# A change to a kernel

A Trainium2 kernel in raw Bass. Each change is traced through the code before it is run; then its result is given, and at the end why.

## The inputs

From the reference program:

~~~python
D_MODEL = 1024
BATCH = 1
SEQ = 256
DEPTH = 1
GRID_W = 64
CTX_LEN = 256
MLA_HEADS = 8
MLA_NOPE = 64
MLA_ROPE = 32
MLA_QK = MLA_NOPE + MLA_ROPE
MLA_V = 64
Q_LORA = 384
KV_LORA = 256
NA_HEADS = 8
NA_DIM = 64
NA_WIN_H = 8
NA_WIN_W = 16
MIX_WIDTH = MLA_HEADS * MLA_V + NA_HEADS * NA_DIM
Q_COLS = Q_LORA + NA_HEADS * NA_DIM
KV_COLS = KV_LORA + MLA_ROPE + 2 * NA_HEADS * NA_DIM
N_GROUPS = 4
EXPERTS_PER_GROUP = 4
N_EXPERTS = N_GROUPS * EXPERTS_PER_GROUP
TOP_K_IN_GROUP = 2
D_EXPERT = 512
Q_BLOCK = 128
ROPE_THETA = 10000.0
NORM_EPS = 1e-6
MASK_VALUE = -1e30
CHUNK = 64
D_MIX = D_MODEL
HEAD_DIM = 64
N_HEADS_A = 8
N_HEADS_B = 8
D_A = N_HEADS_A * HEAD_DIM
D_B = N_HEADS_B * HEAD_DIM
SG_BLOCK = 128
D_FF = 2816
CONV_W = 3
EPS = 1e-6
D_IN = 2 * D_A + 3 * D_B + N_HEADS_B
_drawn_inputs = setup_inputs
def setup_inputs(seed=0):
    out = dict(first_inputs(seed))
    for name, value in second_inputs(seed + 1).items():
        if name != "x":
            out[name + "_2"] = value
    return out
def setup_inputs(seed=0):
    import zlib
    import numpy as np
    out = dict(_drawn_inputs(seed))
    spreads = {}
    factors = {'b_mod': 2.728,
     'norm_attn_g': 8.0,
     'norm_ffn_g': 4.956,
     'q_a_norm_g': 8.0,
     'kv_a_norm_g': 8.0,
     'na_rel_bias': 4.467,
     'b_router_group': 8.0,
     'b_router_expert': 8.0,
     'norm_mix_g_2': 3.508,
     'sg_ln_g_2': 7.938,
     'norm_ffn_g_2': 11.191,
     'b_conv_2': 22.955,
     'norm_final_g_2': 21.554,
     'sg_b_2': 3.254}
    for name, (base, spread) in spreads.items():
        noise = np.random.default_rng([zlib.crc32(name.encode()), seed]).standard_normal(out[name].shape)
        drawn = base * np.exp(spread * noise) if base else spread * noise
        out[name] = __import__('jax').numpy.asarray(drawn.astype(out[name].dtype))
    for name, factor in factors.items():
        out[name] = (out[name] * factor).astype(out[name].dtype)
    return out
~~~

## The kernel

This version passes the check below. Parts that the changes do not touch are left out, as marked.

~~~python
from contextlib import ExitStack
import concourse.bass as bass
from concourse import mybir
P = 128
T = 256
D = 1024
KD = D // P
NT = T // P
H = 8
HD = 64
QK = 96
NOPE, ROPE = 64, 32
QL, KVL = 384, 256
# ... lines 14 to 25 left out
SLOTS = 6
SLOT = 4096
# ... lines 28 to 30 left out
L_QL, L_KVL, L_NAQ, L_NAK, L_NAV, L_UQ, L_UKV = range(4, 11)
# ... lines 32 to 41 left out
def slot_of(n):
    if n < L_MOE:
        return (3, 4, 5, 2,  3, 4, 5, 3, 4, 5, 3,  4, 5, 3, 4, 5, 3, 4, 5,  3, 4)[n]
    if n < L_IN2:
        return (3, 4, 5, 0, 1, 2)[(n - L_MOE) % 6]
    if n < L_UP:
        return (3, 4, 5, 2, 3,  4, 5)[n - L_IN2]
    if n < L_DOWN:
        return 2 + (n - L_UP) % 2
    return (4, 5, 3, 2, 4, 5)[n - L_DOWN]
def last_in_slot(n):
    before = [m for m in range(n) if slot_of(m) == slot_of(n)]
    return before[-1] if before else None
def landed_count(n):
    first = L_IN2 if n >= L_IN2 else 0
    return 16 * sum(1 for m in range(first, n + 1) if slot_of(m) == slot_of(n))
def columns(widths):
    at, out = 0, {}
    for name, w in widths:
        out[name] = at
        at += w
    return out, at
VEC, NVEC = columns([("c", 16), ("b_mod", 48), ("g_attn", 8), ("g_ffn", 8), ("g_qa", 3), ("g_kva", 2),
                     ("g_final", 8), ("g_mix2", 8), ("g_ffn2", 8), ("b_conv", 44), ("w_conv", 132),
# ... lines 66 to 78 stand in the diff
PROD2 = ([("va", i, "A") for i in range(2)] + [("u", i, "A") for i in range(2)] + [("q", 0, "A"), ("f", 0, "D"),
         ("k", 0, "A"), ("cq", 0, "D")] + [("nck", i, "A") for i in range(4)] + [("q", 1, "A"), ("k", 1, "A")]
         + [("v", i, "A") for i in range(2)] + [(kind, i, "A") for i in range(2, 4) for kind in ("q", "k")])
# ... lines 82 to 87 left out
def chunks(prod, loads, narrow):
    out = []
    for n, (kind, i, _e) in enumerate(prod):
        if kind in narrow:
            first, cols = narrow[kind]
            out.append((loads[kind], 0, KD, first + i * cols, cols, n))
        elif kind in loads and i == 0:
# ... lines 95 to 102 stand in the diff
CHUNK1 += [(L_OUT + m // 4, 0, KD, (m % 4) * P, P, None) for m in range(KD)]
CHUNK2 += [(L_OUT2 + m // 4, 0, KD, (m % 4) * P, P, None) for m in range(KD)]
def chunks_of(chunk, n):
# ... lines 106 to 109 left out
    return sum(1 for m in range(c) if CHUNK2[m][5] is not None and PROD2[CHUNK2[m][5]][0] in STRIPS2)
def copied(prod, n):
    e = prod[n][2]
# ... lines 113 to 118 stand in the diff
                      wr_d, w_gate, w_up, w_down, w_in2, wf_d, sgw_d, w_out2, w_up2, w_down2, gfin_d, out_d):
    with ExitStack() as ctx:
        def sb(name, shape):
            return ctx.enter_context(nc.sbuf_tensor(name, shape, F32))
        def sem(name):
            return ctx.enter_context(nc.semaphore(name))
        bank = [ctx.enter_context(nc.psum_tensor(f"bank{i}", [P, 512], F32)) for i in range(8)]
        with ExitStack() as first:
            def sb_first(name, shape):
                return first.enter_context(nc.sbuf_tensor(name, shape, F32))
            ring = sb_first("ring", [P, SLOTS, SLOT])
            mixT = sb_first("mixT", [P, KD, T])
            osb = sb_first("osb", [P, NT, D])
            big = sb_first("big", [P, 4096])
            arena = sb_first("arena", [P, 9216])
        with ExitStack() as early:
            def sb_early(name, shape):
                return early.enter_context(nc.sbuf_tensor(name, shape, F32R))
            sb_early("below_slot_2", [P, 2, SLOT])
            hT_lo = sb_early("hT_lo", [P, KD, 2 * T])
            sb_early("below_big", [P, 3 * SLOT + 2 * KD * T])
            hT_hi = sb_early("hT_hi", [P, KD, 2 * T])
        def sb_r(name, shape):
            return ctx.enter_context(nc.sbuf_tensor(name, shape, F32R))
# ... lines 143 to 152 left out
        con = sb("con", [P, NCON])
# ... lines 154 to 160 left out
        wr = sb("wr", [P, KD, 32])
        cs = sb("cs", [P, KD, 32])
        mod = sb("mod", [P, 48, 2])
# ... lines 164 to 169 left out
        posm = sb("posm", [P, 2 * NE])
        turns_f = sb("turns_f", [P, 3])
        tiny = sb("tiny", [P, 16])
# ... lines 173 to 185 stand in the diff
        logit_parts = lat[:, 512:769]
        wr_x = lat[:, 1024:1280].rearrange("p (k n) -> p k n", n=32)
        h2tok = osb
        pick_t = arena[:, 0:2048].rearrange("p (q e s) -> p q e s", q=NT, s=CAP)
        pick_w = arena[:, 2048:2304].rearrange("p (q e s) -> p q e s", q=NT, s=CAP)
        place = arena[:, 4096:6400].rearrange("p (i t) -> p i t", t=T)
        ysb = arena[:, 6400:7424]
# ... lines 193 to 195 left out
        naq = arena[:, 4096:5120].rearrange("p (i t) -> p i t", t=T)
        nak = arena[:, 5120:7168].rearrange("p (i t) -> p i t", t=2 * T)
        nav = arena[:, 7168:9216].rearrange("p (j n) -> p j n", n=512)
# ... lines 199 to 201 left out
        ug = arena[:, 4096:5120].rearrange("p (n c) -> p n c", c=512)
        vg = arena[:, 5120:6144].rearrange("p (n c) -> p n c", c=512)
        q2 = arena[:, 6144:7168].rearrange("p (i t) -> p i t", t=T)
        k2 = arena[:, 7168:8192].rearrange("p (i t) -> p i t", t=T)
        v2 = arena[:, 8192:9216].rearrange("p (n c) -> p n c", c=512)
        yconv = lat[:, 0:1024].rearrange("p (b g t) -> p b g t", b=2, t=T)
        qlat = lat[:, 0:768].rearrange("p (i t) -> p i t", t=T)
# ... lines 209 to 216 stand in the diff
        tri = con[:, CON["tri"]:CON["tri"] + P]
        upper = con[:, CON["upper"]:CON["upper"] + P]
# ... lines 219 to 227 stand in the diff
        desc = con[:, CON["desc"]:CON["desc"] + 4]
        def ptT(a, h):
            if a < 2:
                return osb[:, h % 2, :].rearrange("p (j t) -> p j t", t=T)
            return big[:, 3072 + 512 * (h % 2):3584 + 512 * (h % 2)].rearrange("p (j t) -> p j t", t=T)
        def chunk_src(chunk, c):
            load, k, nk, col, cols, _ = chunk[c]
# ... lines 235 to 237 left out
        def chunk_part(part, chunk, c):
            _, _, nk, _, cols, _ = chunk[c]
# ... lines 240 to 245 left out
        def down_half_of(d, half):
            at = (2 * (d % 2) + half) * D
# ... lines 248 to 266 left out
        normed = sem("normed")
# ... lines 268 to 270 left out
        shifted, shifted_lo = sem("shifted"), sem("shifted_lo")
        chunk_hi, chunk_lo = [sem(f"chunk_hi{i}") for i in range(2)], [sem(f"chunk_lo{i}") for i in range(2)]
        strip_read = sem("strip_read")
        prod_ready, prod_a, prod_d = sem("prod_ready"), sem("prod_a"), sem("prod_d")
        lat_sq, lat_ss, lat_var, lat_std, lat_done = (sem("lat_sq"), sem("lat_ss"), sem("lat_var"),
                                                      sem("lat_std"), sem("lat_done"))
        kr_done, kr_spread = sem("kr_done"), sem("kr_spread")
# ... lines 278 to 307 left out
        out_done = sem("out_done")
        def through(n):
            def product(prod, kind, i):
# ... lines 311 to 320 stand in the diff
                return chunk_lo[0], OUT1 + 4 * (n - L_OUT + 1)
            if n < L_OUT2:
                return chunk_lo[1], max(c for c in range(len(CHUNK2)) if CHUNK2[c][0] == n) + 1
# ... lines 324 to 337 left out
        NORM_BANK = [7, 7, 0, 7]
        NORM_STEP, SUMMED, NORMED, SQUARED = [0, 2, 3, 4], [0, None, 2, 3], [0, None, 16, 24], [None, None, 0, 8]
        TAIL = 4
# ... lines 341 to 346 stand in the diff
                prev = last_in_slot(n)
                if prev is not None and not L_MOE <= prev < L_IN2:
                    sp.wait_ge(*through(prev))
                sp.dma_start(ring[:, slot_of(n), 0:cols], src).then_inc(
                    (landed2 if n >= L_IN2 else landed)[slot_of(n)], 16)
            def w_in_part(name):
                first, width = W_IN[name]
# ... lines 354 to 360 left out
            sp.dma_start(con[:, CON_FIRST:NCON], con_d[:, CON_FIRST:NCON]).then_inc(in_rest, 16)
            issue(L_NAQ, *w_in_part("naq"))
            sp.dma_start(row[:, :], row_d.broadcast_to([P, NROW])).then_inc(in_row, 16)
            sp.dma_start(wr[:, :, :], wr_d).then_inc(in_row, 16)
# ... lines 365 to 372 left out
            def expert_loads(i, before=None):
                for j in range(6):
                    n = L_MOE + j
                    if before is None:
                        sp.wait_ge(*((proj_out, KD) if slot_of(n) < 3 else through(last_in_slot(n))))
# ... lines 378 to 380 left out
                    sp.dma_start(ring[:, slot_of(n), :], src).then_inc(landed[slot_of(n)], 16)
# ... lines 382 to 398 left out
            with sp.Fori(0, (N_UP - 1) // 2 - 1) as i:
                for e in range(2):
                    sp.wait_ge(wide_lo, i * 8 + (4 * e + 4))
                    sp.dma_start(ring[:, slot_of(L_UP + e), :], w_up2[i * 2 + (2 + e)]
                                 ).then_inc(landed2[slot_of(L_UP + e)], 16)
            issue(L_UP + N_UP - 1, w_up2[N_UP - 1])
            for n in range(N_DOWN):
                k = min(4, NP - 4 * n)
                issue(L_DOWN + n, w_down2[:, 4 * n * D:(4 * n + k) * D], k * D)
            for q in range(NT):
                for half in range(2):
                    cols = slice(half * 512, (half + 1) * 512)
                    sp.wait_ge(row_out, 2 * q + half + 1)
                    sp.dma_start(out_d[q * P:(q + 1) * P, cols], outtok[:, q, cols]).then_inc(out_done, 16)
# ... lines 413 to 420 stand in the diff
                    pool.wait_ge(kr_spread, 1)
                pool.dma_start(arena[:, 2048 * half:2048 * (half + 1)],
                               bias_d[:, 2048 * half:2048 * (half + 1)]).then_inc(in_bias, 16)
                pool.wait_ge(in_bias, 16 * (half + 1))
                b = arena[:, 2048 * half:2048 * (half + 1)].rearrange("p (a n) -> p a n", n=GRID_W)
                nc.gpsimd.tensor_tensor(b, b, namask.unsqueeze(1).broadcast_to([P, 32, GRID_W]),
# ... lines 427 to 434 left out
            pool.dma_start(wr[:, :, :], wf_d).then_inc(in_wf, 16)
            pool.wait_ge(prod2_a, copied(PROD2, at2("nck", 3))[1])
# ... lines 437 to 442 left out
            pool.dma_start(g_row, gfin_d.broadcast_to([P, D])).then_inc(in_gfin, 16)
        @block.scalar
        def _(act):
            steps = [0]
            def link(ins):
                steps[0] += 1
                ins.then_inc(astep, 1)
                act.wait_ge(astep, steps[0])
            act.dma_start(vec[:, :], vec_d).then_inc(in_vec, 16)
            act.dma_start(con[:, 0:CON_FIRST], con_d[:, 0:CON_FIRST]).then_inc(in_con, 16)
# ... lines 453 to 457 left out
            nc.scalar.activation(hT[:, :, 0:T], xT[:, :, :], ACT.Square).then_inc(squares[0], 1)
# ... lines 459 to 464 left out
            def chunk_to_hi(stage, chunk, c):
                load = chunk[c][0]
                if c == 0 or chunk[c - 1][0] != load:
                    act.wait_ge((landed2 if load >= L_IN2 else landed)[slot_of(load)], landed_count(load))
# ... lines 469 to 472 left out
            for s in range(2):
# ... lines 474 to 477 left out
                for k in range(KD):
                    act.wait_ge(normed, NORMED[0] + KD * s + k + 1)
                    nc.scalar.activation(hT_hi[:, k, s * T:(s + 1) * T], hT[:, k, s * T:(s + 1) * T], ACT.Identity,
                                         bias=mod[:, k, s:s + 1]).then_inc(shifted, 1)
            def out_of_psum(n):
                kind, i, e = PROD[n]
                src = bank[n % 4]
                act.wait_ge(prod_ready, n + 1)
                scale = 1.0
                if kind == "ql":
                    dst, src = qlat[:, i, :], src[:, 0:T]
                elif kind == "kvl":
                    dst, src = kvlat[:, i, :], src[:, :]
                elif kind == "naq":
                    dst, src, scale = naq[:, i, :], src[:, 0:T], HD ** -0.5
                elif kind == "nak":
# ... lines 494 to 503 stand in the diff
            done = 0
            for n, (kind, i, e) in enumerate(PROD):
                if n == 5:
                    act.wait_ge(prod_d, copied(PROD, 3)[1])
                    act.wait_ge(prod_a, copied(PROD, 4)[1])
# ... lines 509 to 513 left out
                for c in chunks_after(CHUNK1, n):
                    act.wait_ge(prod_ready, n + 1)
# ... lines 516 to 518 left out
            def exps(units, A, s):
# ... lines 520 to 524 left out
                nc.scalar.activation(att[:, s % 3, 0:nk * P], bank[s % 2][:, 0:nk * P], ACT.Exp,
                                     bias=nmax[:, u:u + 1], accum_out=rsum[:, u:u + 1]).then_inc(A["exped"], 1)
# ... lines 527 to 541 left out
            def mod_copy(s):
                if s % 4 == 2 and s // 4 < 8:
# ... lines 544 to 546 left out
                    nc.scalar.activation(modp2, bank[7][:, :], ACT.Copy).then_inc(mod_copied, 1)
            attention(UNITS, ATT[0], mod_copy)
            act.wait_ge(prod_ready, NAV_DONE)
# ... lines 550 to 576 left out
            for q in range(NT):
                for half in range(2):
                    nc.scalar.activation(h2tok[:, q, half * 512:(half + 1) * 512], xtok(q, half)[:, :], ACT.Identity,
                                         scale=rs[:, 4 + q:5 + q]).then_inc(tok_a, 1)
# ... lines 581 to 585 left out
            with act.Fori(0, windows) as w:
                def inputs(p):
                    act.wait_ge(gathered, p)
                    for k in range(4):
                        nc.scalar.activation(xs[:, k, :], bank[0][:, k * P:(k + 1) * P], ACT.Identity,
                                             bias=mod[:, 24 + k, 0:1], scale=A2[:, k:k + 1]).then_inc(xs_a, 1)
# ... lines 592 to 617 left out
            for k in range(KD):
                act.wait_ge(normed, NORMED[2] + k + 1)
                nc.scalar.activation(h2_hi[:, k, :], h2[:, k, :], ACT.Copy).then_inc(h2_hi_done, 1)
            def out_of_psum2(n):
# ... lines 622 to 624 left out
                if kind == "u":
                    ins = nc.scalar.activation(ug[:, i, :], src[:, :], ACT.Gelu)
                elif kind == "va":
                    ins = nc.scalar.activation(vg[:, i, :], src[:, :], ACT.Gelu)
                elif kind == "nck":
                    ins = nc.scalar.activation(nck[:, 2 * i:2 * i + 2, :].rearrange("p a t -> p (a t)"), src[:, :],
                                               ACT.Copy, scale=-1.0)
                elif kind == "v":
                    ins = nc.scalar.activation(v2[:, i, :], src[:, :], ACT.Copy)
                elif kind == "q":
                    ins = nc.scalar.activation(q2[:, i, :], src[:, 0:T], ACT.Copy, scale=HD ** -0.5)
                elif kind == "k":
                    ins = nc.scalar.activation(k2[:, i, :], src[:, 0:T], ACT.Copy)
                ins.then_inc(prod2_a, 1)
# ... lines 639 to 653 left out
            nc.scalar.activation(logit_parts[:, 0:T], bank[4][:, 0:T], ACT.Copy).then_inc(f_copied, 1)
# ... lines 655 to 662 left out
            nc.scalar.activation(small[:, 1, 0:16], small[:, 1, 0:16], ACT.Ln, bias=1.0).then_inc(f_ln, 1)
# ... lines 664 to 669 left out
            for b in range(2):
                act.wait_ge(sg_t, b + 1)
                nc.scalar.activation(mix_hi[1][:, 2 * b:2 * b + 2, :].rearrange("p a t -> p (a t)"),
                                     bank[SG_BANK[b]][:, :], ACT.Copy).then_inc(sg_a, 1)
# ... lines 674 to 685 left out
            def up_hi(j, half):
                nc.scalar.activation(granule(w_hi, j, half), up_half_of(j, half), ACT.Copy).then_inc(wide_hi, 1)
            def down_hi(d, half):
                if d % 2 == 0 and half == 0:
                    act.wait_ge(landed2[slot_of(L_DOWN + d // 2)], landed_count(L_DOWN + d // 2))
                nc.scalar.activation(w_hi[:, d % 2, half, :], down_half_of(d, half), ACT.Copy).then_inc(wide_hi, 1)
            def hidden_hi(at, b, n):
                act.wait_ge(hid_done, n)
                nc.scalar.activation(hid_hi[:, at, :], yconv[:, b, 1, :], ACT.Copy).then_inc(hid_hi_done, 1)
            def after_out2(m):
# ... lines 696 to 698 left out
                elif m < 6:
                    if m == 4:
                        act.wait_ge(landed2[slot_of(L_UP)], landed_count(L_UP))
                    up_hi(0, m - 4)
            norm(3, resid2, after_out2)
            for k in range(KD):
                act.wait_ge(normed, NORMED[3] + k + 1)
                nc.scalar.activation(h2_hi[:, k, :], h2[:, k, :], ACT.Copy).then_inc(h2_hi_done, 1)
            for half in range(2):
                up_hi(1, half)
            def pair(i, j, first=False, last=False):
# ... lines 710 to 722 left out
                for g in range(2):
                    at = i * 4 + (j + 22 * g)
                    nc.scalar.activation(yconv[:, b, g, :], bank[j % 4][:, g * T:(g + 1) * T], ACT.Identity,
                                         bias=vec[:, bass.ds(at + VEC["b_conv"], 1)],
                                         scale=vec[:, bass.ds(at + (VEC["w_conv"] + 88), 1)]).then_inc(conv0, 1)
# ... lines 728 to 750 left out
        def _(pe):
            def slot(n, k):
                return ring[:, slot_of(n), 0:SLOT // k * k].rearrange("p (k n) -> p k n", k=k)
            def arrive(n):
                pe.wait_ge((landed2 if n >= L_IN2 else landed)[slot_of(n)], landed_count(n))
# ... lines 756 to 770 left out
            def square_sum(part):
                pe.wait_ge(squares[0], part + 1)
                at = slice(part * T, (part + 1) * T)
# ... lines 774 to 789 left out
            def latent_sums():
# ... lines 791 to 793 left out
                                            start=(k == 0), stop=(k == 2))
                last.then_inc(lat_ss, 1)
                for k in range(2):
# ... lines 797 to 803 stand in the diff
                    part, x, done = ((w_hi, x_hi, hi_done), (w_lo, x_hi, None), (w_hi, x_lo, lo_done))[n]
                    if part is w_lo:
                        pe.wait_ge(chunk_lo[stage], c + 1)
                    for k in range(KD):
                        if done is not None:
                            pe.wait_ge(done[0], done[1] + k + 1)
# ... lines 810 to 815 stand in the diff
                    c = cs_[k // 2]
                    if k % 2 == 0:
                        pe.wait_ge(chunk_hi[stage], c + 1)
# ... lines 819 to 828 left out
            for n, (kind, i, _e) in enumerate(PROD):
                if n == N_BEFORE_LAT:
                    pe.wait_ge(in_rest, 16)
                    latent_sums()
                bank_free(PROD, n, prod_a, prod_d)
# ... lines 834 to 876 stand in the diff
                if s >= 2:
                    pe.wait_ge(A["exped"], s - 1)
                lo = 64 * (h % 2)
                if a == 0:
                    lhs, rhs = qT[:, h, q * P:(q + 1) * P], kT[:, h, :]
                elif a == 1:
                    lhs, rhs = naq[lo:lo + 64, h // 2, q * P:(q + 1) * P], nak[lo:lo + 64, h // 2, :]
# ... lines 884 to 919 left out
            pe.wait_ge(prod_a, total(PROD, "A"))
            pe.wait_ge(prod_d, total(PROD, "D"))
            pe.wait_ge(kr_spread, 1)
# ... lines 923 to 982 left out
            router(7, slice(0, T), wr_x, xT[:, 7, :]).then_inc(logits_part, 1)
# ... lines 984 to 1204 left out
            def beside_attention(s):
# ... lines 1206 to 1227 left out
                if s in (13, 14):
                    if s == 13:
                        pe.wait_ge(prod2_a, copied(PROD2, at2("k", 3))[1])
# ... lines 1231 to 1281 left out
            for j in range(4):
                up_pair(0, j, True)
                if j == 0:
                    pe.wait_ge(normed, NORMED[3] + KD)
# ... lines 1286 to 1322 left out
        def _(dve):
            steps = [0]
            def link(ins):
                steps[0] += 1
                ins.then_inc(vstep, 1)
                dve.wait_ge(vstep, steps[0])
            V = nc.vector
            def bc(ap, axis, shape):
                return ap.unsqueeze(axis).broadcast_to(shape)
# ... lines 1332 to 1337 left out
            V.memset(tiny[:, :], 0.0).then_inc(mod_first, 1)
# ... lines 1339 to 1345 left out
            V.tensor_scalar(rstd[:, 0:T], bank[7][:, 0:T], 1.0 / D, EPS, ALU.mult, ALU.add).then_inc(var, 1)
# ... lines 1347 to 1349 left out
            V.tensor_tensor(hT[:, :, T:2 * T], ctxT, ctxT, ALU.mult).then_inc(squares[0], 1)
# ... lines 1351 to 1356 left out
            for s in range(2):
# ... lines 1358 to 1364 left out
                for k in range(KD):
                    src = (xT, ctxT)[s][:, k, :]
                    V.scalar_tensor_tensor(hT[:, k, s * T:(s + 1) * T], src, A1[:, k, s:s + 1],
                                           rstd[:, s * T:(s + 1) * T], ALU.mult, ALU.mult).then_inc(normed, 1)
                if s == 0:
                    for c in range(3):
                        chunk_to_lo(0, CHUNK1, c)
                for k in range(KD):
                    dve.wait_ge(shifted, KD * s + k + 1)
                    V.scalar_tensor_tensor(hT_lo[:, k, s * T:(s + 1) * T], hT[:, k, s * T:(s + 1) * T],
# ... lines 1375 to 1384 stand in the diff
                dve.wait_ge(prod_ready, n + 1)
                if kind == "ql":
                    ins = V.tensor_copy(qlat[:, i, :], src[:, 0:T])
# ... lines 1388 to 1419 stand in the diff
                    V.tensor_scalar(rq, bank[4][:, 0:T], 1.0 / QL, EPS, ALU.mult, ALU.add).then_inc(lat_var, 1)
                    V.tensor_scalar(rkv, bank[5][:, :], 1.0 / KVL, EPS, ALU.mult, ALU.add).then_inc(lat_var, 1)
                    dve.wait_ge(lat_std, 2)
                    link(V.reciprocal(rq, rq))
                    link(V.reciprocal(rkv, rkv))
                    dve.wait_ge(prod_a, copied(PROD, 4)[1])
# ... lines 1426 to 1435 left out
            def maxes(units, A, s):
# ... lines 1437 to 1444 left out
                if a == 2:
                    if s == 0:
                        dve.wait_ge(nck_done, 2)
                    key = nck0[:, h, :] if q == 0 else nck[:, h, :]
# ... lines 1449 to 1451 left out
            def scale(units, A, s):
# ... lines 1453 to 1487 left out
            V.tensor_tensor(wr_x, wr[:, :, :], bc(A2[:, :], 2, [P, KD, 32]), ALU.mult).then_inc(wr_scaled, 1)
# ... lines 1489 to 1495 left out
            def norm(r, gain, dst):
# ... lines 1497 to 1500 left out
                for k in range(KD):
                    V.scalar_tensor_tensor(dst[:, k, :], xT[:, k, :], gain(k), bank[NORM_BANK[r]][:, T:2 * T],
                                           ALU.mult, ALU.mult).then_inc(normed, 1)
# ... lines 1504 to 1507 left out
            V.tensor_scalar(rs[:, 4:6], rs[:, 4:6], 1.0 / D, EPS, ALU.mult, ALU.add).then_inc(var, 1)
            small_rows = [small[:, n:n + 2, 0:20] for n in range(0, 14, 2)]
            added, ones1, ones2, both_, best, values, marks = small_rows
            def rows(t):
# ... lines 1512 to 1521 left out
            for q in range(NT):
                ins = V.scalar_tensor_tensor(values[:, q, :], bank[3][:, 288 + 32 * q:308 + 32 * q], rs[:, 4 + q:5 + q],
# ... lines 1524 to 1539 left out
            V.tensor_tensor(rows(added), rows(values), over_row(per_row(best)), ALU.subtract).then_inc(ediff, 1)
# ... lines 1541 to 1560 left out
            with dve.Fori(0, windows) as w:
                dve.wait_ge(scattered, w * 9 + 1)
                slots = posm[:, :].rearrange("p (q e) -> p q e", q=NT)
                V.tensor_tensor(pick_t[:, :, 0:2, :], iota.unsqueeze(1).unsqueeze(1).broadcast_to([P, NT, 2, CAP]),
                                bc(slots[:, :, 0:2], 3, [P, NT, 2, CAP]), ALU.is_equal).then_inc(picked_t, 1)
# ... lines 1566 to 1578 left out
                def pair(i, last=False):
                    dve.wait_ge(posm_moved, w + 1)
                    for q in range(NT):
                        ins = V.tensor_tensor(pick_w[:, q],
# ... lines 1583 to 1645 left out
            def heads(t):
                return t.rearrange("p (h d) -> p h d", h=H)
            def layer_norm():
# ... lines 1649 to 1657 left out
                V.tensor_scalar(vr, vr, 1.0 / HD, EPS, ALU.mult, ALU.add).then_inc(ln_var, 1)
# ... lines 1659 to 1675 left out
            for b in range(2):
                dve.wait_ge(sg_mm, b + 1)
                at = slice(4 * b * HD, 4 * (b + 1) * HD)
# ... lines 1679 to 1682 left out
                V.tensor_tensor(gated[:, :, at], gated[:, :, at], ug[:, :, at], ALU.mult).then_inc(sg_done, 1)
# ... lines 1684 to 1686 left out
            dve.wait_ge(prod2_d, total(PROD2, "D"))
# ... lines 1688 to 1702 left out
            def up_lo(at, j, half):
                dve.wait_ge(wide_hi, at)
# ... lines 1705 to 1723 left out
            def hidden_lo(at, b, n):
                dve.wait_ge(hid_hi_done, n)
                low_part(hid_lo[:, at, :], yconv[:, b, 1, :], hid_hi[:, at, :]).then_inc(hid_lo_done, 1)
# ... lines 1727 to 1763 left out
            for q in range(NT):
# ... lines 1765 to 1770 left out
                for half in range(2):
                    cols = slice(half * 512, (half + 1) * 512)
                    V.scalar_tensor_tensor(outtok[:, q, cols], ytok(q, half)[:, :], rs[:, 4 + q:5 + q], g_row[:, cols],
                                           ALU.mult, ALU.mult).then_inc(row_out, 1)
def kernel(**inputs):
# ... lines 1776 to 1791 left out
    wr = _np.concatenate([a["w_router_group"][0], a["w_router_expert"][0]], axis=1).reshape(KD, P, 20)
    wr = _np.concatenate([wr, _np.zeros((KD, P, 12), _np.float32)], axis=2)
    i, j = _np.arange(P)[:, None], _np.arange(P)[None]
    con = _np.zeros((P, NCON), _np.float32)
    con[:, CON["ident"]:CON["ident"] + P] = i == j
    con[:, CON["tri"]:CON["tri"] + P] = _np.where(j <= i, 0.0, -BIG)
    con[:, CON["upper"]:CON["upper"] + P] = i <= j
    con[:, CON["ones"]:CON["ones"] + P] = 1.0
# ... lines 1800 to 1815 stand in the diff
    con[:, CON["pick"] + 1] = i[:, 0] % 32 == 1
    con[:, CON["pick20"]:CON["pick20"] + 20] = i % 32 == _np.arange(20)
    q, k = _np.arange(T), _np.arange(T)
    dr = k[None] // GRID_W - q[:, None] // GRID_W + 7
    dc = _np.clip(k[None] % GRID_W - q[:, None] % GRID_W + 15, 0, 30)
    bias = a["na_rel_bias"][0][:, dr, dc].reshape(H, NT, P, T).transpose(2, 0, 1, 3).reshape(P, -1)
    def by_columns(w, width=512):
        k, n = w.shape[0] // P, w.shape[1] // width
        return w.reshape(k, P, n, width).transpose(2, 1, 0, 3).reshape(n, P, k * width)
    def by_expert(w):
        return w.reshape(NE, -1, P, w.shape[2]).transpose(0, 2, 1, 3).reshape(NE, P, SLOT)
    def by_rows(w):
        return w.reshape(-1, P, w.shape[1]).transpose(1, 0, 2).reshape(P, -1)
    w_in = a["w_in"][0]
# ... lines 1830 to 1839 stand in the diff
        "sgw": a["sg_w_2"][0].transpose(2, 0, 1), "w_out2": by_columns(a["w_out_2"][0]),
        "w_up2": w_up2, "w_down2": by_rows(a["w_down_2"][0]), "gfin": a["norm_final_g_2"][None],
    }
# ... lines 1843 to 1851 left out
~~~

## The check

Each version is built for the chip and then run in the instruction-level simulator with its race detector on. The run must end, and the outputs must be finite and agree with the reference within bounds. A version can fail by a data race, a semaphore race, a deadlock, NaN or inf, wrong values, a read of memory that it has not written, or a refusal by the build. The simulator fills memory that was never written with NaN and refuses most reads of bytes that still belong to an earlier tile. The race detector takes semaphore waits and drains, with what follows from them, as order. Queue order serves between TensorE's matmuls and transposes, except in the row-tile case below; on another engine it does not order a compute instruction's write after an earlier compute instruction's read, whatever the distance. It also counts as data races, when nothing orders them, two engines on one PSUM bank and 32-partition quadrant, reads included; two matmuls from different row tiles of one tiling mode into one bank and quadrant; and two Pool instructions in which different Q7 cores both read or both write the same 16 partitions, the cores being counted from each operand's start partition. A wait on an engine's compute instruction covers its earlier compute instructions. Most reads of SBUF or PSUM bytes last written under another tensor's name are refused, padding included.

## Change 1, to the kernel above

~~~diff
--- before.py
+++ after.py
@@ -66,13 +66,15 @@
                      ("sg_b", 8)])
 ROW, NROW = columns([("b_router", 20), ("f_bias", 8), ("sg_ln", 512)])
 CON, NCON = columns([("upper", 128), ("ones", 128), ("pick", 2), ("pick20", 20), ("ident", 128), ("tri", 128),
-                     ("namask", 64), ("rot", 32), ("cos", 512), ("sin", 512), ("desc", 4), ("iota", 64)])
+                     ("namask", 64), ("same", 128), ("turn", 128), ("rot", 128), ("cos", T), ("sin", T), ("desc", 4),
+                     ("iota", 64)])
 CON_FIRST = CON["ident"]
 PROD = ([("ql", i, "AD"[i % 2]) for i in range(3)] + [("kvl", 0, "D"), ("kvl", 1, "A"), ("kr", 0, "D")]
         + [("naq", i, "AD"[i % 2]) for i in range(4)]
-        + [("nak", i, "AD"[i % 2]) for i in range(4)] + [("nav", i, "AD"[i % 2]) for i in range(4)]
-        + [("rotk", 0, "D")] + [("uq", i, "AD"[i % 2]) for i in range(8)] + [("kn", i, "A") for i in range(4)]
-        + [p for i in range(4) for p in (("rotq", i, "D"), ("kn", i + 4, "A"))]
+        + [("nak", i, "AD"[i % 2]) for i in range(4)] + [("krs", 0, "D"), ("rotk", 0, "D")]
+        + [("nav", i, "AD"[i % 2]) for i in range(4)]
+        + [("ur", 0, "A"), ("ur", 1, "D"), ("uq", 0, "A"), ("uq", 1, "D"), ("rotq", 0, "D"), ("uq", 2, "A"),
+           ("uq", 3, "A"), ("kn", 0, "A"), ("kn", 1, "D"), ("kn", 2, "A"), ("kn", 3, "D")]
         + [("vm", i, "AD"[i % 2]) for i in range(4)])
 N_BEFORE_LAT = 10
 W_IN = {"ql": (0, QL), "kvl": (QL, 288), "naq": (QL + 288, 512), "nak": (QL + 800, 512), "nav": (QL + 1312, 512)}
@@ -95,8 +97,8 @@
             last = max(m for m, p in enumerate(prod) if p[0] == kind)
             out += [(loads[kind], 2 * j, 2, 0, 512, last) for j in range(4)]
     return out
-CHUNK1 = chunks(PROD, {"ql": L_QL, "kvl": L_KVL, "kr": L_KVL, "naq": L_NAQ, "nak": L_NAK, "nav": L_NAV},
-                {"ql": (0, P), "kvl": (0, P), "kr": (192, QK), "naq": (0, P), "nak": (0, P)})
+CHUNK1 = chunks(PROD, {"ql": L_QL, "kvl": L_KVL, "naq": L_NAQ, "nak": L_NAK, "nav": L_NAV},
+                {"ql": (0, P), "kvl": (0, P), "naq": (0, P), "nak": (0, P)})
 CHUNK2 = chunks(PROD2, {"va": L_IN2, "u": L_IN2 + 1, "q": L_IN2 + 2, "k": L_IN2 + 3, "v": L_IN2 + 4},
                 {"q": (0, P), "k": (0, P)})
 OUT1, OUT2 = len(CHUNK1), len(CHUNK2)
@@ -113,6 +115,10 @@
     return e, sum(1 for p in prod[:n + 1] if p[2] == e)
 def total(prod, e):
     return sum(1 for p in prod if p[2] == e)
+def rope_group(h):
+    return 2 * (1 - h % 2) + h // 2 % 2
+def nope_rows(h):
+    return slice(NOPE * (h % 2), NOPE * (h % 2) + NOPE)
 UNITS = [(a, h, q, 4) for a in range(2) for h in range(H) for q in range(NT)]
 UNITS2 = [(2, h, q, q + 1) for h in range(H) for q in range(NT)]
 def block_pair_kernel(nc, xT_d, ctxT_d, vec_d, row_d, con_d, w_mod, w_in, w_uq, w_ukv, bias_d, w_out,
@@ -173,13 +179,13 @@
         turns_i = ctx.enter_context(nc.sbuf_tensor("turns_i", [P, 2], mybir.dt.int32))
         ctxT = osb[:, :, :].rearrange("p a (b t) -> p (a b) t", t=T)
         hT = arena[:, 0:4096].rearrange("p (k t) -> p k t", t=2 * T)
-        qT = big[0:QK, 0:2048].rearrange("p (h t) -> p h t", t=T)
+        qT = big[:, 0:2048].rearrange("p (h t) -> p h t", t=T)
         vm = big[:, 2048:4096].rearrange("p (j n) -> p j n", n=512)
         h2 = big[:, 0:2048].rearrange("p (k t) -> p k t", t=T)
         sgw = big[:, 2048:3072].rearrange("p (h t) -> p h t", t=P)
         outtok = ring[:, 2, 0:2048].rearrange("p (q n) -> p q n", n=D)
         g_row = arena[:, 7168:8192]
-        kT = arena[0:QK, 0:4096].rearrange("p (h t) -> p h t", t=2 * T)
+        kT = arena[:, 0:4096].rearrange("p (h t) -> p h t", t=2 * T)
         bias = arena[:, 0:4096].rearrange("p (h q n) -> p h q n", q=NT, n=T)
         modp = mixT[:, :, :].rearrange("p a t -> p (a t)")
         modp2 = lat[:, 0:512]
@@ -209,8 +215,10 @@
         kvlat = lat[:, 768:1792].rearrange("p (i t) -> p i t", t=2 * T)
         rq = mixT[:, 0, :]
         rkv = mixT[:, 2:4, :].rearrange("p a t -> p (a t)")
-        kr = mixT[64:96, 4:6, :].rearrange("p a t -> p (a t)")
-        rtmp = mixT[64:96, 6:8, :].rearrange("p a t -> p (a t)")
+        kr = mixT[:, 4:6, :].rearrange("p a t -> p (a t)")
+        rtmp = mixT[:, 6:8, :]
+        kr_parts = osb[:, 0, 0:512]
+        qr = osb[:, 0, 512:1024].rearrange("p (r t) -> p r t", t=T)
         attf = att[:, :, :].rearrange("p a b -> p (a b)")
         sq = attf.rearrange("p (k t) -> p k t", t=T)
         ident = con[:, CON["ident"]:CON["ident"] + P]
@@ -219,9 +227,8 @@
         upper_ones = con[:, CON["upper"]:CON["upper"] + 2 * P]
         ones = con[:, CON["ones"]:CON["ones"] + P]
         namask = con[:, CON["namask"]:CON["namask"] + 64]
-        rot = con[64:96, CON["rot"]:CON["rot"] + 32]
-        cos = con[64:96, CON["cos"]:CON["cos"] + 512]
-        sin = con[64:96, CON["sin"]:CON["sin"] + 512]
+        same, turn, rot = (con[:, CON[name]:CON[name] + P] for name in ("same", "turn", "rot"))
+        cos, sin = (con[:, CON[name]:CON[name] + T] for name in ("cos", "sin"))
         iota = con[:, CON["iota"]:CON["iota"] + CAP]
         pick20 = con[:, CON["pick20"]:CON["pick20"] + 20]
         pick = con[:, CON["pick"]:CON["pick"] + 2]
@@ -311,10 +318,12 @@
                 return [p[:2] for p in prod].index((kind, i)) + 1
             if n < 4:
                 return mod_streamed, n + 1
+            if n == L_KVL:
+                return prod_ready, product(PROD, "kr", 0)
             if n < L_UQ:
                 return chunk_lo[0], max(c for c in range(len(CHUNK1)) if CHUNK1[c][0] == n) + 1
             if n < L_MOD2:
-                return prod_ready, product(PROD, *{L_UQ: ("uq", 7), L_UKV: ("vm", 3)}[n])
+                return prod_ready, product(PROD, *{L_UQ: ("uq", 3), L_UKV: ("vm", 3)}[n])
             if n < L_OUT:
                 return mod_streamed, n - L_MOD2 + 5
             if n < L_MOE:
@@ -341,6 +350,8 @@
         def ytok(q, half):
             return bank[4 + 2 * q + half]
         NAV_DONE = [p[:2] for p in PROD].index(("nav", 3)) + 1
+        KR_DONE = [p[:2] for p in PROD].index(("kr", 0)) + 1
+        UQ_FIRST = [p[:2] for p in PROD].index(("ur", 0))
         @block.sync
         def _(sp):
             def issue(n, src, cols=SLOT):
@@ -413,8 +424,18 @@
             sp.wait_ge(out_done, 16 * 2 * NT)
         @block.gpsimd
         def _(pool):
+            def rope_rows(h):
+                return slice(32 * rope_group(h), 32 * rope_group(h) + 32)
+            pool.wait_ge(shifted_lo, 2 * KD)
+            pool.wait_ge(prod_ready, KR_DONE)
+            for h in range(4):
+                other = 32 * (rope_group(h) ^ 1)
+                ins = nc.gpsimd.memset(kT[other:other + 32, h:H:4, :], 0.0)
             pool.wait_ge(kr_done, 1)
-            nc.gpsimd.tensor_copy(kT[64:96, :, :], kr.unsqueeze(1).broadcast_to([32, H, 512])).then_inc(kr_spread, 1)
+            for h in range(4):
+                ins = nc.gpsimd.tensor_copy(kT[rope_rows(h), h:H:4, :],
+                                            kr[rope_rows(h), :].unsqueeze(1).broadcast_to([32, 2, 512]))
+            ins.then_inc(kr_spread, 1)
             for half in range(2):
                 pool.wait_ge(ATT[0]["scores"], 8 * (half + 1))
                 if half == 0:
@@ -494,10 +515,14 @@
                     dst, src = nak[:, i, :], src[:, :]
                 elif kind == "nav":
                     dst, src = nav[:, i, :], src[:, :]
+                elif kind == "ur":
+                    dst, src, scale = qr[:, i, :], src[:, 0:T], QK ** -0.5
                 elif kind == "uq":
-                    dst, src, scale = qT[:, i, :], src[0:QK, 0:T], QK ** -0.5
+                    nc.scalar.activation(qT[nope_rows(0), 2 * i, :], src[nope_rows(0), 0:T], ACT.Copy, scale=QK ** -0.5)
+                    dst, src, scale = qT[nope_rows(1), 2 * i + 1, :], src[nope_rows(1), 0:T], QK ** -0.5
                 elif kind == "kn":
-                    dst, src = kT[0:NOPE, i, :], src[0:NOPE, :]
+                    nc.scalar.activation(kT[nope_rows(0), 2 * i, :], src[nope_rows(0), :], ACT.Copy)
+                    dst, src = kT[nope_rows(1), 2 * i + 1, :], src[nope_rows(1), :]
                 elif kind == "vm":
                     dst, src = vm[:, i, :], src[:, :]
                 nc.scalar.activation(dst, src, ACT.Copy, scale=scale).then_inc(prod_a, 1)
@@ -797,7 +822,7 @@
                     last = nc.tensor.matmul(bank[5][:, :], ones, attf[:, 768 + 512 * k:1280 + 512 * k],
                                             start=(k == 0), stop=(k == 1))
                 last.then_inc(lat_ss, 1)
-            loads = {"uq": L_UQ, "kn": L_UKV, "vm": L_UKV}
+            loads = {"ur": L_UQ, "kn": L_UKV, "vm": L_UKV}
             def tile_product(stage, chunk, c, dst, x_hi, x_lo, hi_done, lo_done, passes=range(3)):
                 pe.wait_ge(chunk_hi[stage], c + 1)
                 for n in passes:
@@ -810,6 +835,18 @@
                         last = nc.tensor.matmul(dst, chunk_part(part, chunk, c)[:, k, :], x[:, k, :],
                                                 start=(part is w_hi and x is x_hi and k == 0),
                                                 stop=(x is x_lo and k == KD - 1))
+                return last
+            def rope_keys(dst, shift):
+                pe.wait_ge(normed, NORMED[0] + 2 * KD)
+                w = ring[:, slot_of(L_KVL), 0:KD * 288].rearrange("p (k n) -> p k n", k=KD)
+                for k in range(KD):
+                    g = 32 * (k % 4)
+                    nc.tensor.matmul(shift[g:g + 32, :], w[:, k, KVL:KVL + ROPE], mod[:, k, :],
+                                     start=(k < 4), stop=(k >= 4))
+                for k in range(KD):
+                    g = 32 * (k % 4)
+                    last = nc.tensor.matmul(dst[g:g + 32, :], w[:, k, KVL:KVL + ROPE], hT[:, k, :],
+                                            start=(k < 4), stop=(k >= 4))
                 return last
             def strip_product(stage, chunk, cs_, dst, x_hi, x_lo, release=None, ks=range(KD)):
                 for k in ks:
@@ -834,43 +871,47 @@
                 dst = bank[n % 4]
                 if kind in loads and i == 0:
                     arrive(loads[kind])
-                if kind in ("ql", "kvl", "kr", "naq", "nak"):
+                if kind == "kr":
+                    arrive(L_KVL)
+                    last = rope_keys(dst, bank[4][:, T:T + 2])
+                elif kind in ("ql", "kvl", "naq", "nak"):
                     c = chunks_of(CHUNK1, n)[0]
                     cols = T if kind in ("ql", "naq") else 2 * T
-                    m = QK if kind == "kr" else P
                     first = {0: 0, 3: KD}.get(n)
-                    last = tile_product(0, CHUNK1, c, dst[0:m, 0:cols], hT_hi[:, :, 0:cols], hT_lo[:, :, 0:cols],
+                    last = tile_product(0, CHUNK1, c, dst[:, 0:cols], hT_hi[:, :, 0:cols], hT_lo[:, :, 0:cols],
                                         None if first is None else (shifted, first),
                                         None if first is None else (shifted_lo, first))
                 elif kind == "nav":
                     last = strip_product(0, CHUNK1, chunks_of(CHUNK1, NAV_DONE - 1), dst[:, :],
                                          hT_hi[:, :, i * P:(i + 1) * P], hT_lo[:, :, i * P:(i + 1) * P])
-                elif kind == "uq":
-                    if i == 0:
+                elif kind in ("uq", "ur"):
+                    if n == UQ_FIRST:
                         pe.wait_ge(lat_done, 5)
                         pe.wait_ge(prod_ready, n)
                     w = ring[:, slot_of(L_UQ), 0:2304].rearrange("p (k n) -> p k n", k=3)
+                    at = (i if kind == "uq" else 4 + i) * P
                     for k in range(3):
-                        last = nc.tensor.matmul(dst[0:QK, 0:T], w[:, k, i * QK:(i + 1) * QK], qlat[:, k, :],
+                        last = nc.tensor.matmul(dst[:, 0:T], w[:, k, at:at + P], qlat[:, k, :],
                                                 start=(k == 0), stop=(k == 2))
                 elif kind == "kn":
                     w = ring[:, slot_of(L_UKV), 0:2048].rearrange("p (k n) -> p k n", k=2)
                     for k in range(2):
-                        last = nc.tensor.matmul(dst[0:NOPE, :], w[:, k, i * P:i * P + NOPE], kvlat[:, k, :],
+                        last = nc.tensor.matmul(dst[:, :], w[:, k, i * P:(i + 1) * P], kvlat[:, k, :],
                                                 start=(k == 0), stop=(k == 1))
                 elif kind == "vm":
-                    w = ring[:, slot_of(L_UKV), 0:2048].rearrange("p (k h n) -> p k h n", k=2, h=H)
+                    w = ring[:, slot_of(L_UKV), 0:2048].rearrange("p (k n) -> p k n", k=2)
                     for k in range(2):
-                        last = nc.tensor.matmul(dst[:, :], kvlat[:, k, i * P:(i + 1) * P], w[:, k, :, NOPE:P],
+                        last = nc.tensor.matmul(dst[:, :], kvlat[:, k, i * P:(i + 1) * P], w[:, k, 512:1024],
                                                 start=(k == 0), stop=(k == 1))
+                elif kind == "krs":
+                    pe.wait_ge(prod_d, copied(PROD, 5)[1])
+                    last = nc.tensor.matmul(dst[:, :], same, kr_parts, start=True, stop=True)
                 elif kind == "rotk":
-                    pe.wait_ge(prod_d, copied(PROD, 5)[1])
-                    last = nc.tensor.matmul(dst[64:96, :], rot, kr, start=True, stop=True)
+                    last = nc.tensor.matmul(dst[:, 0:T], turn, kr_parts[:, 0:T], start=True, stop=True)
                 elif kind == "rotq":
-                    if i == 0:
-                        pe.wait_ge(prod_a, copied(PROD, 25)[1])
-                        pe.wait_ge(prod_d, copied(PROD, 26)[1])
-                    last = nc.tensor.matmul(dst[64:96, :], rot, qT[64:96, 2 * i:2 * i + 2, :], start=True, stop=True)
+                    pe.wait_ge(prod_a, copied(PROD, UQ_FIRST)[1])
+                    pe.wait_ge(prod_d, copied(PROD, UQ_FIRST + 1)[1])
+                    last = nc.tensor.matmul(dst[:, :], rot, qr, start=True, stop=True)
                 last.then_inc(prod_ready, 1)
             def scores(units, A, s):
                 a, h, q, nk = units[s]
@@ -1375,10 +1416,6 @@
                                            mod[:, k, s:s + 1], hT_hi[:, k, s * T:(s + 1) * T].bitcast(F32),
                                            ALU.add, ALU.subtract).then_inc(shifted_lo, 1)
             dve.wait_ge(in_rest, 16)
-            def rotate(q, r, tmp, c, s):
-                link(V.tensor_tensor(tmp, r, s, ALU.mult))
-                link(V.tensor_tensor(q, q, c, ALU.mult))
-                return V.tensor_tensor(q, q, tmp, ALU.add)
             def out_of_psum(n):
                 kind, i, e = PROD[n]
                 src = bank[n % 4]
@@ -1388,32 +1425,44 @@
                 elif kind == "kvl":
                     ins = V.tensor_copy(kvlat[:, i, :], src[:, :])
                 elif kind == "kr":
-                    ins = V.tensor_copy(kr, src[64:96, :])
+                    link(V.tensor_copy(tiny[:, 14:16], bank[4][:, T:T + 2]))
+                    for half in range(2):
+                        at = slice(half * T, (half + 1) * T)
+                        ins = V.tensor_scalar(kr_parts[:, at], src[:, at], tiny[:, 14 + half:15 + half], None, ALU.add)
                 elif kind == "naq":
                     ins = V.tensor_scalar(naq[:, i, :], src[:, 0:T], HD ** -0.5, None, ALU.mult)
                 elif kind == "nak":
                     ins = V.tensor_copy(nak[:, i, :], src[:, :])
                 elif kind == "nav":
                     ins = V.tensor_copy(nav[:, i, :], src[:, :])
+                elif kind == "ur":
+                    ins = V.tensor_scalar(qr[:, i, :], src[:, 0:T], QK ** -0.5, None, ALU.mult)
                 elif kind == "uq":
-                    ins = V.tensor_scalar(qT[:, i, :], src[0:QK, 0:T], QK ** -0.5, None, ALU.mult)
+                    for e in range(2):
+                        ins = V.tensor_scalar(qT[nope_rows(e), 2 * i + e, :], src[nope_rows(e), 0:T], QK ** -0.5, None,
+                                              ALU.mult)
                 elif kind == "kn":
-                    ins = V.tensor_copy(kT[0:NOPE, i, :], src[0:NOPE, :])
+                    for e in range(2):
+                        ins = V.tensor_copy(kT[nope_rows(e), 2 * i + e, :], src[nope_rows(e), :])
                 elif kind == "vm":
                     ins = V.tensor_copy(vm[:, i, :], src[:, :])
+                elif kind == "krs":
+                    V.tensor_tensor(kr[:, 0:T], src[:, 0:T], cos, ALU.mult)
+                    ins = V.tensor_copy(kr[:, T:2 * T], src[:, T:2 * T])
                 elif kind == "rotk":
-                    ins = rotate(kr, src[64:96, :], rtmp, cos, sin)
+                    ins = V.tensor_tensor(rtmp[:, 0, :], src[:, 0:T], sin, ALU.mult)
                 elif kind == "rotq":
-                    q = qT[64:96, 2 * i:2 * i + 2, :]
-                    ins = rotate(q, src[64:96, :].rearrange("p (a t) -> p a t", a=2),
-                                 rtmp.rearrange("p (a t) -> p a t", a=2),
-                                 bc(cos[:, 0:T], 1, [32, 2, T]), bc(sin[:, 0:T], 1, [32, 2, T]))
+                    ins = V.tensor_tensor(rtmp, src[:, :].rearrange("p (r t) -> p r t", t=T), bc(sin, 1, [P, 2, T]), ALU.mult)
                 ins.then_inc(prod_d, 1)
                 if kind == "rotk":
                     dve.wait_ge(prod_d, copied(PROD, n)[1])
-                    dve.sem_inc(kr_done, 1)
-                if kind == "rotq" or kind == "rotk":
+                    V.tensor_tensor(kr[:, 0:T], kr[:, 0:T], rtmp[:, 0, :], ALU.add).then_inc(kr_done, 1)
+                if kind == "rotq":
+                    link(V.tensor_tensor(qr, qr, bc(cos, 1, [P, 2, T]), ALU.mult))
                     dve.wait_ge(prod_d, copied(PROD, n)[1])
+                    for h in range(4):
+                        rows = slice(32 * rope_group(h), 32 * rope_group(h) + 32)
+                        V.tensor_tensor(qT[rows, h:H:4, :], qr[rows], rtmp[rows], ALU.add)
             for n, (kind, i, e) in enumerate(PROD):
                 if n == N_BEFORE_LAT:
                     dve.wait_ge(lat_ss, 2)
@@ -1800,16 +1849,17 @@
     col, key = (i % GRID_W), _np.arange(GRID_W)[None]
     start = _np.clip(col - 8, 0, GRID_W - 16)
     con[:, CON["namask"]:CON["namask"] + GRID_W] = _np.where((key >= start) & (key < start + 16), 0.0, -BIG)
-    r, m = _np.arange(32)[:, None], _np.arange(32)[None]
-    con[64:96, CON["rot"]:CON["rot"] + 32] = _np.where(r == m + 16, -1.0, 0.0) + _np.where(r == m - 16, 1.0, 0.0)
+    r, m = i % 32, j % 32
+    con[:, CON["same"]:CON["same"] + P] = r == m
+    con[:, CON["turn"]:CON["turn"] + P] = _np.where(r == m + 16, -1.0, 0.0) + _np.where(r == m - 16, 1.0, 0.0)
+    con[:, CON["rot"]:CON["rot"] + P] = _np.where(i // 32 == j // 32, con[:, CON["turn"]:CON["turn"] + P], 0.0)
     half = ROPE // 2
     inv = (_np.float32(10000.0) ** (-_np.arange(0, half, 2, dtype=_np.float32) / _np.float32(half))).astype(_np.float32)
     pos = _np.arange(T)
     ang = _np.concatenate([(pos // GRID_W).astype(_np.float32)[:, None] * inv,
                            (pos % GRID_W).astype(_np.float32)[:, None] * inv], axis=1).T
-    con[64:96, CON["cos"]:CON["cos"] + 512] = 1.0
-    con[64:96, CON["cos"]:CON["cos"] + T] = _np.tile(_np.cos(ang), (2, 1))
-    con[64:96, CON["sin"]:CON["sin"] + T] = _np.tile(_np.sin(ang), (2, 1))
+    con[:, CON["cos"]:CON["cos"] + T] = _np.tile(_np.cos(ang), (8, 1))
+    con[:, CON["sin"]:CON["sin"] + T] = _np.tile(_np.sin(ang), (8, 1))
     con[:, CON["desc"]:CON["desc"] + 4] = [4.0, 3.0, 2.0, 1.0]
     con[:, CON["iota"]:CON["iota"] + CAP] = 1 + _np.arange(CAP)
     con[:, CON["pick"]] = i[:, 0] % 32 == 0
@@ -1830,10 +1880,16 @@
     w_in = _np.concatenate([by_rows(w_in[:, at:at + width]) for at, width in
                             ((0, QL), (896, 288), (384, 512), (1184, 512), (1696, 512))], axis=1)
     w_up2 = a["w_up_2"][0].reshape(KD, P, 2, N_UP, 2 * P).transpose(3, 1, 0, 2, 4).reshape(N_UP, P, SLOT)
+    def columns_of(w, heads, first, n):
+        return [w[:, h * (w.shape[1] // H) + first:h * (w.shape[1] // H) + first + n] for h in heads]
+    w_uq, w_ukv = a["w_uq"][0], a["w_ukv"][0]
+    rope_heads = sorted(range(H), key=lambda h: (h // 4, rope_group(h)))
+    w_uq = _np.concatenate(columns_of(w_uq, range(H), 0, NOPE) + columns_of(w_uq, rope_heads, NOPE, ROPE), axis=1)
+    w_ukv = _np.concatenate(columns_of(w_ukv, range(H), 0, NOPE) + columns_of(w_ukv, range(H), NOPE, HD), axis=1)
     feeds = {
         "xT": featuremajor(a["x"][0]), "ctxT": featuremajor(a["ctx"][0]), "vec": vec, "row": row, "con": con,
-        "w_mod": by_columns(a["w_mod"][0]), "w_in": w_in, "w_uq": by_rows(a["w_uq"][0]),
-        "w_ukv": by_rows(a["w_ukv"][0]), "bias": bias, "w_out": by_columns(a["w_out"][0]), "wr": wr.transpose(1, 0, 2),
+        "w_mod": by_columns(a["w_mod"][0]), "w_in": w_in, "w_uq": by_rows(w_uq),
+        "w_ukv": by_rows(w_ukv), "bias": bias, "w_out": by_columns(a["w_out"][0]), "wr": wr.transpose(1, 0, 2),
         "w_gate": by_expert(a["w_gate"][0]), "w_up": by_expert(a["w_up"][0]), "w_down": by_expert(a["w_down"][0]),
         "w_in2": by_columns(a["w_in_2"][0][:, 0:2560]), "wf": _np.concatenate([a["w_in_2"][0][:, 2560:], _np.zeros((D, 24), _np.float32)],
                                                            axis=1).reshape(KD, P, 32).transpose(1, 0, 2),
~~~

### Trace

1. The diff in order.
- `CON`: `same`, `turn` and a wider `rot` come in; `cos` and `sin` shrink to T.
- `PROD`: `krs` and `ur` are added, `uq` and `kn` become head pairs, one `rotq` remains.
- `CHUNK1`: `kr` is dropped. `rope_group` and `nope_rows` are new.
- `qT` goes from `big[0:QK, 0:2048]` to `big[:, 0:2048]`; `kT` becomes `arena[:, 0:4096]`. `kr` and `rtmp` take all partitions of `mixT`; `kr_parts` and `qr` lie in `osb[:, 0, :]`.
- `through`: slot releases for `L_KVL` and `L_UQ`. New constants `KR_DONE` and `UQ_FIRST`.
- Pool: memsets in `kT`, four copies of `kr`.
- ACT and DVE: copies to head-pair rows, new rope arithmetic.
- PE: `rope_keys` into bank 1 and `bank[4][:, T:T+2]`, the new products.
- Host: constants and permuted `w_uq`, `w_ukv`.

2. Constants. Three new 128-column matrices and two of 256 make 896 columns; the old `rot`, `cos` and `sin` made 32 + 512 + 512 = 1056. `con` shrinks by 160 columns, so space closes.

3. Product numbers: `ql` 0-2, `kvl` 3-4, `kr` 5, `naq` 6-9, `nak` 10-13, `krs` 14, `rotk` 15, `nav` 16-19, `ur` 20-21, `uq0` 22, `uq1` 23, `rotq` 24, `uq2` 25, `uq3` 26, `kn` 27-30, `vm` 31-34. The last reader of `L_UQ` is `uq` 3, and of `L_KVL` it is `kr`; both match `through`.

4. Do the eight matmuls of each `rope_keys` loop clear one another's sums? k = 0 writes partitions 0:32 with `start`, k = 1 writes 32:64, k = 3 writes 96:128; k = 4 returns to 0:32 without `start`. The Trainium skill's PSUM page confines a first matmul's clearing to the written 32-partition quadrants of the bank, so the four groups are independent. Each contracts the full 128 rows, so only column tiles differ, not row tiles. `shift` has its own bank. Closed.

5. Are the `rope_keys` inputs written? `pe.wait_ge(normed, NORMED[0] + 2 * KD)` is 16, which covers all of `hT`. ACT's use of `mod[:, k, s:s + 1]` beside the `normed` wait is consistent with `mod` being complete there; its writer is left out. `arrive(L_KVL)` covers the weights. By linearity `w.hT + w.mod` replaces the shifted product; DVE adds the two shift columns through `tiny[:, 14:16]`, and a `link` separates that copy from its use. The latent sums reach bank 4 later: product 9 shares bank 1 with product 5, so its `bank_free` would cover DVE's `kr` copies. That helper's body is left out.

6. Does `kr_parts` overwrite a live `ctxT`, both being `osb`? DVE's printed reads of `ctxT` are the `normed` instructions and the square. DVE writes after `prod_ready` 6, PE reached that after `normed` 16, and that wait covers DVE's earlier reads. The same chain precedes ACT's write of `qr[:, 0]`. Closed by the `normed` wait.

7. Rope keys. `same` has `r == m` modulo 32, so `krs` sums the four partials and repeats the result in all four groups; `turn` does the same with rotation. DVE writes `kr` at 14 and `rtmp[:, 0]` at 15, waits for product 15's `prod_d`, then adds in place with `kr_done`. That wait covers product 14 as well.

8. Can `rotq` overwrite `rtmp` while the key addition still reads it? DVE needs `prod_ready` 25; PE's `rotq` waited for the `prod_d` of `ur` 1, a DVE instruction after the addition. The read is covered. PE's read of `qr` ends before `prod_ready` 25, and the `link` plus the `prod_d` wait precede the four final additions. Both inputs of those additions start at the same partition. Closed.

9. Head layout. `rope_group` gives h = 0: 2, h = 1: 0, h = 2: 3, h = 3: 1, repeating for 4-7.

| h | nope rows | rope rows | remaining rows |
|---|---|---|---|
| 0 | 0:64 | 64:96 | 96:128 |
| 1 | 64:128 | 0:32 | 32:64 |
| 2 | 0:64 | 96:128 | 64:96 |
| 3 | 64:128 | 32:64 | 0:32 |

The host sorts rope heads as 1, 3, 0, 2, then 5, 7, 4, 6, which agrees with the row groups of `ur`. The `kn`, `uq` and `vm` columns also agree.

10. Who writes every row of `kT`? `kn` writes nope rows, Pool copies write rope rows, and `nc.gpsimd.memset(kT[other:other + 32, h:H:4, :], 0.0)` writes the rest. For h = 0 `other` is 96, for h = 3 it is 0. The memset follows `shifted_lo` 16 and `prod_ready` 6, so the DVE and PE reads of `hT` are over, and ACT's too, since `shifted_lo` waits on `shifted`. Every block of 32 partitions is touched from the same start by memset and copy, so the Q7 cores agree. PE's wait on `kr_spread` covers the memsets. `kT` is complete.

11. Who writes every row of `qT`? ACT: `qT[nope_rows(0), 2 * i, :]` and `qT[nope_rows(1), 2 * i + 1, :]`. DVE: the same two row sets, and `qT[rows, h:H:4, :]` for rope rows. For head 0 that is 0:64 and 64:96; for head 2 it is 0:64 and 96:128; for head 7 it is 64:128 and 32:64. No printed line writes the remaining 32 rows of any head. The Pool memset names `kT` alone.

12. Does the score read those rows? The printed line is `lhs, rhs = qT[:, h, q*P:(q+1)*P], kT[:, h, :]`, unchanged in text. `qT` now has 128 partitions, so unit (0, 0, 0) takes `qT[96:128, 0, 0:128]` as stationary data. Before the change the slice ended at partition 96, all of it written.

13. What do those bytes hold? The `early` layout puts `hT_hi` at 2·4096 + 4096 + (3·4096 + 4096) = 28672 elements. `big` starts at 6·4096 + 2048 + 2048 = 28672 elements. The two coincide exactly. ACT fills `hT_hi[:, k, s * T:(s + 1) * T]` on all partitions for k = 0..7 and both s, so `big[96:128, 0:256]` was last written under the name `hT_hi`, with type F32R. A later hidden write of that corner under `big` would rescue it. The old `qT` never covered rows 96:128, and the diff's only additions to `qT` are those in step 11.

14. Could the zero keys make this harmless? In value, yes: the stale numbers are finite and meet the zero rows of `kT`, so the scores would be right. The check still refuses most reads of bytes last written under another tensor's name, padding included. The zeros in `kT` do not stop the PE from reading the other operand.

15. Would something fail earlier? Steps 4 to 10 find no race or illegal operand before the first score. The `osb`, `mixT` and `arena` reuses are views of one tensor name each, so they do not meet the naming rule. `vm` writes `big[:, 2048:4096]` only and does not cover `qT`.

16. Weighing. The certain fault on every schedule is the first MLA score reading the 32 unwritten rows of `qT`, whose bytes still belong to `hT_hi`. The forecast is a refused read; a pass would need an unseen writer of those rows.

Verdict before the run: it reads memory that it has not written, or goes out of bounds (chance of passing: 6 in 100).

### Result

The version read memory that it had not written, or went out of bounds.

~~~text
RuntimeError: Attempt to read data for sbuf tensor big (id: 9) accessed memory that's potentially conflicting with
  - hT_hi (line 142, 
~~~

## Trying a fix

Steps 11 to 14 found it: the message's `big` is the tensor behind `qT`, and its `hT_hi` is the step 13 overlay, still owning head 0's rows 96:128. The message is cut after `line 142`. Zeros must follow `nav` 3, the last printed product reading `hT_hi`.

~~~diff
--- before.py
+++ after.py
@@ -436,4 +436,8 @@
                 ins = nc.gpsimd.tensor_copy(kT[rope_rows(h), h:H:4, :],
                                             kr[rope_rows(h), :].unsqueeze(1).broadcast_to([32, 2, 512]))
+            pool.wait_ge(prod_ready, NAV_DONE)
+            for h in range(4):
+                other = 32 * (rope_group(h) ^ 1)
+                ins = nc.gpsimd.memset(qT[other:other + 32, h:H:4, :], 0.0)
             ins.then_inc(kr_spread, 1)
             for half in range(2):
~~~

Four memsets give every head its missing 32 rows under `big`. `prod_ready` 20 puts them after the reads of `hT_hi`, and `kr_spread`, now on the last memset, orders them before the scores. They touch no row that `uq` or the rope additions write. The later `kr_spread` would deadlock only if a left-out line wanted it before `nav` 3, which is unlikely. A hidden second fault, such as another use of bank 4, is the larger risk. Chance of passing: 84 in 100.

The patched version passed the check.

The pass confirms that writing the four missing row groups under `big` is enough, and that the later `kr_spread` deadlocks nothing; the patched version was not run on a chip. It cures the fault that the check reports; by the code it changes no score, since the rows of `kT` that meet these rows are zero already. The added wait on `prod_ready` is needed, since `nav` products read `hT_hi`; Pool's signal now comes after `nav` 3. The `memset` of `kT` looks redundant against zero queries, since those rows of `arena` would hold finite `hT` values under the same tensor name.

## Why change 1 failed

The rule that decides is the check's own: most reads of SBUF or PSUM bytes last written under another tensor's name are refused, padding included. Before the change `qT` stopped at partition 96 and all of its rows were written.

On a chip the failing version's stale rows are ordinary activations met by `kT` rows set to zero, so by the code only the checker objects; not run.

The trace in hindsight. The forecast was right, and by the real cause: steps 11, 12 and 13 hold and decide it. Both offsets recount to 28672, and the product numbers and head table recount as well.

Step 5 rested on the left-out `bank_free` body and writer of `mod`. Steps 13 and 16 left open a hidden writer of that corner; the message settles that there was none in time, and the patched version passes once Pool writes those rows. Step 14 judged the finite stale values harmless in value but refused, and the message agrees with the refusal.

To carry over. When a change widens what an operand reads, check that every byte it now reads was last written under the tensor name through which it is read; zeros on the other side of a matmul do not excuse the read.
